# A change to a kernel

A Trainium2 kernel in raw Bass. Each change is traced through the code before it is run; then its result is given, and at the end why.

## The inputs

From the reference program:

~~~python
D_MODEL = 1024
BATCH = 1
SEQ = 512
DEPTH = 1
N_MEM = 256
GM_GROUPS = 4
GM_DIM = 128
GM_CHUNK = 128
GM_WIDTH = GM_GROUPS * GM_DIM
DN_HEADS = 4
DN_DK = 128
DN_DV = 128
DN_CHUNK = 64
CONV_W = 4
DN_QK = DN_HEADS * DN_DK
DN_V = DN_HEADS * DN_DV
MIX_WIDTH = GM_WIDTH + DN_V
D_FF = 4 * D_MODEL
XA_HEADS = 4
XA_DIM = D_MODEL // XA_HEADS
EPS = 1e-6
IN_SIZES = (GM_WIDTH, GM_WIDTH, DN_QK, DN_QK, DN_V, DN_V, DN_HEADS, DN_HEADS)
D_IN = 2 * GM_WIDTH + 2 * DN_QK + 2 * DN_V + 2 * DN_HEADS
CONV_WIDTH = D_MODEL
CONV_K = 3
HEAD_DIM = 64
N_Q_HEADS = 8
N_KV_HEADS = 2
GQA_GROUP = N_Q_HEADS // N_KV_HEADS
WINDOW = 128
BLOCK = WINDOW
ROPE_THETA = 10000.0
Q_WIDTH = N_Q_HEADS * HEAD_DIM
KV_WIDTH = N_KV_HEADS * HEAD_DIM
D_FF_2 = 2816
FFN_CONV_K = 3
EPS_2 = 1e-5
IN_SIZES_2 = (CONV_WIDTH, CONV_WIDTH, CONV_WIDTH, Q_WIDTH, KV_WIDTH, KV_WIDTH, D_MODEL, D_MODEL)
IN_WIDTH = sum(IN_SIZES_2)
IN_SPLITS = tuple(int(c) for c in np.cumsum(IN_SIZES_2)[:-1])
def setup_inputs(seed=0):
    out = dict(first_inputs(seed))
    for name, value in second_inputs(seed + 1).items():
        if name != "x":
            out[name + "_2"] = value
    return out
def setup_inputs(seed=0):
    import zlib
    import numpy as np
    out = dict(_drawn_inputs(seed))
    spreads = {}
    factors = {'gm_ln_g': 7.479,
     'gm_ln_b': 6.807,
     'gm_bs': 5.257,
     'dn_onorm': 5.26,
     'norm_xa': 8.0,
     'norm_mem': 8.0,
     'norm_mix_w_2': 2.923,
     'b_attn_out_2': 43.984,
     'sinks_2': 51.584,
     'norm_ffn_w_2': 13.571,
     'ffn_conv_b_2': 18.792,
     'norm_final_w_2': 8.255,
     'norm_ffn': 7.991,
     'b_in_2': 3.647}
    for name, (base, spread) in spreads.items():
        noise = np.random.default_rng([zlib.crc32(name.encode()), seed]).standard_normal(out[name].shape)
        drawn = base * np.exp(spread * noise) if base else spread * noise
        out[name] = __import__('jax').numpy.asarray(drawn.astype(out[name].dtype))
    for name, factor in factors.items():
        out[name] = (out[name] * factor).astype(out[name].dtype)
    return out
~~~

## The kernel

This version passes the check below. Parts that the changes do not touch are left out, as marked.

~~~python
from contextlib import ExitStack
import numpy as np
import concourse.bass as bass
from concourse import mybir
F32 = mybir.dt.float32
F32R = mybir.dt.float32r
I32 = mybir.dt.int32
ALU = mybir.AluOpType
ACT = mybir.ActivationFunctionType
AXIS_X = mybir.AxisListType.X
P = 128
D = 1024
KT = D // P
S = 512
NC = S // P
M = 256
MC = M // P
H = 4
XD = D // H
XT = XD // P
FF = 4 * D
FT = FF // P
F2T = 2816 // P
TAPS1, TAPS2 = 4, 3
PAD = TAPS1 - 1
EPS, EPS_2 = 1e-6, 1e-5
QH, KVH, HD = 8, 2, 64
QT = QH * HD // P
MASKED = -1e30
FFN_PARTS = [(k, min(k + KT, FT)) for k in range(0, FT, KT)]
FFN2_PARTS = [(k, min(k + KT, F2T)) for k in range(0, F2T, KT)]
SLOTS = 4
LEAD = SLOTS - 1
FRONT = 3
EARLY = 3
WARM = 11
BANKS = 4
A_INPUT, A_MEMORY, A_CROSS, A_FFN, A_SECOND, A_FFN2, A_FINAL, A_LAST = range(8)
B_MIX, B_CROSS, B_FFN, B_CONV, B_ATTN, B_MERGED, B_FFN2 = 0, 1, 2, 6, 7, 8, 9
HALVES = {"down2a": (A_FINAL, slice(0, S // 2)), "down2b": (A_LAST, slice(S // 2, S))}
HALF_OF = dict(HALVES.values())
KEPT = KT
ON_DVE = (A_INPUT, *HALF_OF)
def weight_order():
    out = []
    def add(name, n, k0=0, k1=KT):
        out.append((name, n, k0, k1))
# ... lines 48 to 59 left out
            add(name, n)
    for k0, k1 in FFN_PARTS:
        for n in range(k0, k1):
            add("ffn_w1", n)
        for n in range(KT):
            add("ffn_w2", n, k0, k1)
    for n in range(QT):
        add("q2", n)
    add("k2", 0)
    add("v2", 0)
    for n in range(KT):
        add("cc2", n)
        add("cx2", n)
        add("cb2", n)
    for n in range(KT):
        add("gc2", n)
        add("conv_out2", n)
    for n in range(KT):
        add("ga2", n)
        add("attn_out2", n, 0, QT)
    for n in range(KT):
        add("mix2", n)
# ... lines 82 to 89 left out
VALUE_BLOCKS = KT // 2
WEIGHTS = weight_order()
N_PROJ = len(WEIGHTS)
N_LOADS = N_PROJ - KEPT
FIRST_EXTRA = N_LOADS - (KEPT - SLOTS)
PROJ = {(name, n, k0): j for j, (name, n, k0, k1) in enumerate(WEIGHTS)}
COLUMNS = {}
# ... lines 97 to 104 left out
N_COLUMNS = sum(n for _, n in COLUMNS.values())
ROWS = {}
for _name, _n in (("gm_bs", H * P), ("a_log", H), ("dt_bias", H)):
    ROWS[_name] = (sum(n for _, n in ROWS.values()), _n)
N_ROWS = sum(n for _, n in ROWS.values())
LEVELS = P.bit_length() - 1
EYE, ONES, UPPER, BOUND, BAND = 0, 1, 2, 3, 4
HALF = P // 2
BLOCKS = [slice(r * HALF, (r + 1) * HALF) for r in range(2)]
LEVEL0 = 6
EYE_BLOCKS = LEVELS - 1
N_MATRICES = LEVEL0 + (EYE_BLOCKS + 2) // 2
def constant_matrices():
    j, i = np.indices((P, P))
    before = np.where(i > j, 0.0, MASKED)
    own = np.where(i <= j, 0.0, MASKED)
    out = [np.eye(P), np.ones((P, P)), j <= i, np.where(j <= i, 0.0, MASKED), before, own]
    j, i = j[:, :HALF] % HALF, i[:, :HALF]
    for level in range(LEVELS - 1):
        b = 1 << level
        out.append((i // (2 * b) == j // (2 * b)) & (i // b % 2 == 1) & (j // b % 2 == 0))
    out.append(i == j)
    out.append(np.zeros((P, N_MATRICES * P - sum(m.shape[1] for m in out))))
    return np.concatenate([np.asarray(m, np.float32) for m in out], axis=1)
PAIRS = [(n, g, pair) for n in range(NC) for pair in range(QT // 2) for g in range(KVH)]
PER_BLOCK = KVH * QT // 2
TURNED = QT + 1
def interleave(main, filler, main_steps, filler_steps):
    for i, _ in enumerate(main):
        if (i + 1) * filler_steps // main_steps > i * filler_steps // main_steps:
            next(filler, None)
    for _ in filler:
        pass
def schedule():
    out, done, split = [], set(), [0]
    def add(kind, n=0):
        out.append((kind, n))
    def split_ahead(j):
        while split[0] < min(j + LEAD + 1, N_LOADS) and (split[0] < SLOTS or split[0] - SLOTS in done or (
                split[0] >= FIRST_EXTRA and PROJ["gate2", F2T - 1, 0] in done)):
            add("split", split[0])
            split[0] += 1
    def project(name, n, k0=0, ka=None, kb=None):
        j = PROJ[name, n, k0]
        ka, kb = WEIGHTS[j][2] if ka is None else ka, WEIGHTS[j][3] if kb is None else kb
        if j < FRONT:
            done.add(j)
            return
        split_ahead(j)
        add("mm", (j, ka, kb))
        if kb == WEIGHTS[j][3]:
            done.add(j)
    def first_split(j):
        add("split", j)
        split[0] = j + 1
    aside, convolved, normed_heads = [], [], []
    def halves_and_aside(name, n):
        project(name, n, kb=KT // 2)
        while convolved:
            add("shape", convolved.pop(0))
        if aside:
            aside.pop(0)()
        yield
        project(name, n, ka=KT // 2)
        if aside:
            aside.pop(0)()
    def conv_qkv(n):
        yield from halves_and_aside("qkv", n)
        if n in (0, H):
            yield
        add("conv", n)
        convolved.append(n)
        yield
    def gates():
        project("logits", 0)
        yield
        add("logits")
        yield
        add("rates")
        yield
        add("decays")
        yield
        add("mix_bias")
        yield
    def scaled(h):
        add("norms", h)
        normed_heads.append(h)
# ... lines 192 to 217 left out
    def memory_norm():
        for t in range(KT):
            add("square", (A_MEMORY, t))
        yield
        add("root", A_MEMORY)
        yield
        add("row", A_MEMORY)
# ... lines 225 to 238 left out
    def recurrence():
        for c in range(NC):
            add("fresh", c)
            if c:
                yield
            add("state", c)
            yield
# ... lines 246 to 299 left out
    def beside_recurrence():
        yield from filler
        yield from memory_keys_and_values()
# ... lines 303 to 308 left out
    for _ in memory:
        pass
    def normed(g, t):
        add("stage", (g, t))
        add("square", (g, t))
    def begin_between(tiles, g):
        for (name, n), step in zip(tiles, ("root", "row")):
            project(name, n)
            add(step, g)
# ... lines 318 to 322 left out
    def attend_out(h):
        for d in range(XT):
            add("attend_out", h * XT + d)
            add("b", (B_CROSS, h * XT + d))
# ... lines 327 to 357 left out
    for p, (k0, k1) in enumerate(FFN_PARTS):
        if k1 == FT:
            add("tables")
        for n in range(k0, k1):
            if n >= 2:
                project("ffn_w1", n)
            add("relu", n)
            add("b", (B_FFN + p, n - k0))
        for n in range(KT):
            project("ffn_w2", n, k0)
            add("residual", (("ffn_w2", k0), n))
            if k1 == FT:
                normed(A_SECOND, n)
                add("square2", n)
    begin_between([("q2", n) for n in range(2)], A_SECOND)
    for n in range(TURNED):
        if n >= 2:
            project(*(("q2", n) if n < QT else ("k2", 0)))
        add("leave_q", n)
        if n:
            add("rotate", n - 1)
        if n < QT:
            add("normed", n)
    project("v2", 0)
    add("rotate", QT)
    add("value")
    for n in range(QT, KT):
        add("normed", n)
    def window_attention():
        for g in range(KVH):
            add("scores", g)
        yield
        for count in range(0, len(PAIRS), KVH):
            for g in range(KVH):
                if count + KVH + g < len(PAIRS):
                    add("scores", count + KVH + g)
            yield
            for g in range(KVH):
                add("turn_probs", count + g)
            yield
            if (count + KVH) % PER_BLOCK == 0:
                add("attended", count // PER_BLOCK)
                yield
    def conv_branch():
        for n in range(KT):
            project("cc2", n)
            add("cc", n)
            if n == 0:
                add("value_turn")
            yield
            project("cx2", n)
            add("cx", n)
            yield
            project("cb2", n)
            add("cb", n)
            add("b", (B_CONV, n))
            yield
        for n in range(KT):
            project("gc2", n)
            add("gate_c", n)
            yield
            project("conv_out2", n)
            add("conv_out", n)
            yield
    interleave(conv_branch(), window_attention(), 5 * KT, NC * (2 * QT // 2 + 1) + 1)
    for t in range(QT):
        add("b", (B_ATTN, t))
    for n in range(KT):
        project("ga2", n)
        add("gate_a", n)
        project("attn_out2", n)
# ... lines 429 to 468 left out
SCHEDULE = schedule()
PLACE = {}
# ... lines 471 to 473 left out
    def __init__(self, handle, kind, per):
        self.handle, self.before, self.total = handle, {}, 0
        for n in PLACE[kind]:
            self.before[n] = self.total, per(n)
            self.total += per(n)
    def at(self, n=0, i=None):
        base, count = self.before[n]
        i = count if i is None else i
        assert 1 <= i <= count
        return self, base + i
class Landing:
    def __init__(self, handle):
        self.handle = handle
    def at(self, times=1):
        return self, 16 * times
class Waits:
    def __init__(self, engine):
        self.engine, self.seen = engine, {}
    def wait_ge(self, signal, value):
        if value > self.seen.get(signal, 0):
            self.seen[signal] = value
            self.engine.wait_ge(signal.handle, value)
class Turns:
    def __init__(self, size, table):
        self.slot, self.before = {}, {}
        held, last, at = [None] * size, [None] * size, 0
        for kind, n in SCHEDULE:
# ... lines 501 to 511 left out
def temp_turns(kind, n):
# ... lines 513 to 538 left out
    if kind == "tables":
        return [("+", ("angle", 0)), ("+", ("turns", 0)), ("-", ("angle", 0)), ("-", ("turns", 0))]
    if kind == "relu":
        return [("+", ("relu", n))]
    if kind == "b" and B_FFN <= n[0] < B_CONV:
        return [("-", ("relu", (n[0] - B_FFN) * KT + n[1]))]
    if kind == "rotate":
        return [("+", ("other", n)), ("-", ("other", n))]
    if kind == "value":
        return [("+", ("value", 0))]
    if kind == "value_turn":
        return [("-", ("value", 0))]
    if kind == "cc":
        return [("+", ("cc", n))]
# ... lines 553 to 573 left out
def square_turns(kind, n):
    if kind == "square" and n[1]:
        return [("+", ("square", n)), ("-", ("square", n))]
    if kind == "square2" and n:
        return [("+", ("square2", n)), ("-", ("square2", n))]
    if kind == "shape" and n < 2 * H:
        return [("+", ("unit", n))]
    if kind == "sums":
        return [("-", ("unit", n)), ("-", ("unit", H + n))]
    if kind == "out_square":
        return [(act, ("out", h)) for h in (2 * n, 2 * n + 1) for act in "+-"]
    return []
# ... lines 586 to 596 left out
    if kind in ("row", "rates", "decays", "mix_bias", "sums", "mix", "decay", "turn", "out",
                "value_turn", "turn_probs", "attended"):
# ... lines 599 to 630 left out
TEMPS, SQUARES, SIDES = Turns(5, temp_turns), Turns(2, square_turns), Turns(4, side_turns)
def over_tokens(ap, n):
    return ap.unsqueeze(1).broadcast_to([ap.shape[0], n, ap.shape[1]])
def along(ap, n):
    return ap.unsqueeze(2).broadcast_to([ap.shape[0], ap.shape[1], n])
def chunked(ap):
    return ap.rearrange("p (c d) -> p c d", c=NC)
def heads(ap):
    return ap.rearrange("p (h d) -> p h d", h=H)
def chunk(c):
    return slice(c * P, (c + 1) * P)
def build_program(nc, x_in, mem_in, front_in, weights_in, ws_in, columns_in, rows_in, sinks_in, matrices_in,
                  positions_in, out):
    with ExitStack() as base:
        def sbuf(name, shape, dtype=F32, stack=None):
            return (stack or base).enter_context(nc.sbuf_tensor(name, shape, dtype))
        def semaphore(name):
            return base.enter_context(nc.semaphore(name))
        def signal(name, kind, per=1):
            return Signal(semaphore(name), kind, per if callable(per) else lambda n: per)
        def landing(name):
            return Landing(semaphore(name))
# ... lines 653 to 667 left out
        banks = [base.enter_context(nc.psum_tensor(f"bank{i}", [P, S], F32)) for i in range(8)]
# ... lines 669 to 713 left out
        rope_cos = sbuf("rope_cos", [P, S], stack=second)
        rope_sin = sbuf("rope_sin", [P, S], stack=second)
        q2 = sbuf("q2", [P, QT, S], stack=second)
        k2 = sbuf("k2", [P, S], stack=second)
# ... lines 718 to 733 left out
        def split_weights(j):
            if j < FIRST_EXTRA:
                return w_hi[:, j % SLOTS, :], w_lo[:, j % SLOTS, :]
            at = (j - FIRST_EXTRA) * 2
            return tuple(a[:, at:at + 2, :].rearrange("p t s -> p (t s)") for a in (a_hi, a_lo))
        def column(name, n=0):
            at, size = COLUMNS[name]
            assert n < size
            return columns[:, at + n:at + n + 1]
        def row(name, a=0, b=None):
            at, size = ROWS[name]
            return rows[:, at + a:at + (size if b is None else b)]
        def blocked(bank):
            return bank[:, 0:NC * HALF].rearrange("p (c d) -> p c d", c=NC)
        def by_head(ap):
            return ap.rearrange("p (h c) -> p h c", h=H)
        def by_chunk(ap):
            return ap.rearrange("p (h c) -> p c h", h=H)
        def temp(name, n=0):
            return wide[TEMPS.slot[name, n]][:, PAD:]
        def temp_wide(name, n=0):
            return wide[TEMPS.slot[name, n]]
        def square(name, n):
            return squares[SQUARES.slot[name, n]][:, :]
        def side(name, n=0):
            return banks[BANKS + SIDES.slot[name, n]][:, :]
        def root_of(g):
            return narrow[:, 14 if g == A_LAST else g, :]
        def norms(h):
            return (narrow[:, 7 + h, i * NC:(i + 1) * NC] for i in range(4))
        OUT_ROOT, ROOT_TWO, ROOT_BOTH = (narrow[:, i, :] for i in (11, 12, 13))
# ... lines 765 to 772 left out
        warm_ready = Landing(semaphore("warm_ready"))
# ... lines 774 to 809 left out
        zero_dve = Landing(semaphore("zero_dve"))
# ... lines 811 to 829 left out
        attend_turn_pe, attend_turn_act = signal("attend_turn_pe", "attend_turn", MC), signal("attend_turn_act", "attend_turn", MC)
        attend_out_pe = signal("attend_out_pe", "attend_out")
        gain_dve = signal("gain_dve", "tables")
        tables_dve, tables_act = signal("tables_dve", "tables", 18), signal("tables_act", "tables", 2)
        relu_dve, relu_act = signal("relu_dve", "relu"), signal("relu_act", "relu")
        leave_q_dve, leave_q_act = signal("leave_q_dve", "leave_q"), signal("leave_q_act", "leave_q")
        rotate_act, rotate_dve, rotate_pool = signal("rotate_act", "rotate"), signal("rotate_dve", "rotate"), signal("rotate_pool", "rotate", 2)
        normed_dve = signal("normed_dve", "normed")
        value_dve, value_act = signal("value_dve", "value"), signal("value_act", "value")
        value_turn_pe, value_turn_act = signal("value_turn_pe", "value_turn"), signal("value_turn_act", "value_turn")
        scores_pe, scores_dve, scores_act, scores_pool = (
            signal("scores_pe", "scores"), signal("scores_dve", "scores", 7), signal("scores_act", "scores", 3), signal("scores_pool", "scores"))
        turn_probs_pe, turn_probs_act = signal("turn_probs_pe", "turn_probs"), signal("turn_probs_act", "turn_probs")
# ... lines 843 to 853 left out
        def multiplied(name, n, k0=0):
            j = PROJ[name, n, k0]
            return mm_pe.at((j, mm_from[j], WEIGHTS[j][3]))
# ... lines 857 to 870 left out
        def full(name, n, k0=0):
            return banks[PROJ[name, n, k0] % BANKS][:, :]
        def value_bank(half, c):
            return banks[(PROJ["xa_wv", 0, 0] + 2 * half + c) % BANKS][:, :]
        RESIDUALS = ["w_out", "xa_wo", *(("ffn_w2", k0) for k0, _ in FFN_PARTS), "mix2", *(("down2", k0) for k0, _ in FFN2_PARTS[:-1])]
        BEFORE_STAGE = {A_CROSS: "w_out", A_FFN: "xa_wo", A_SECOND: ("ffn_w2", FFN_PARTS[-1][0]), A_FFN2: "mix2",
                        **{g: (name, FFN2_PARTS[-1][0]) for name, (g, _) in HALVES.items()}}
        def stage_source(g, t):
            if g == A_INPUT:
                return x0[:, t, :], column("norm_mix", t), x_tile_landed[t].at()
            if g == A_MEMORY:
                return mem_x[:, t, :], column("norm_mem", t), mem_landed.at()
            gain = {A_CROSS: column("norm_xa", t), A_FFN: column("norm_ffn", t), A_SECOND: gain12[:, t:t + 1],
                    A_FFN2: column("norm_ffn2", t), A_FINAL: column("norm_final2", t), A_LAST: column("norm_final2", t)}[g]
            return xs[:, t, HALF_OF.get(g, slice(0, S))], gain, residual_dve.at((BEFORE_STAGE[g], t))
        def a_free(g):
            return {A_MEMORY: ("gate", H - 1), A_CROSS: ("xa_wv", KT - 1), A_FFN: ("xa_wq", KT - 1),
                    A_SECOND: ("ffn_w1", FT - 1), A_FFN2: ("ga2", KT - 1)}[g]
# ... lines 889 to 902 left out
        def merged_slot(n):
            return (n + QT) % KT
        def b_slot(g, n):
            return merged_slot(n) if g == B_MERGED else n
# ... lines 907 to 920 left out
        OPERAND = {"qkv": A_INPUT, "logits": A_INPUT, "gu": A_INPUT, "gv": A_INPUT, "gate": A_INPUT, "xa_wk": A_MEMORY,
# ... lines 922 to 924 left out
        def b_generation(name, k0):
            if name in ("ffn_w2", "down2", *HALVES):
                return (B_FFN if name == "ffn_w2" else B_FFN2) + k0 // KT
            return {"w_out": B_MIX, "xa_wo": B_CROSS, "conv_out2": B_CONV, "attn_out2": B_ATTN, "mix2": B_MERGED}[name]
        def temp_free(name, n=0):
# ... lines 930 to 934 left out
                return b_dve.at((B_FFN + i // KT, i % KT))
            if what == "y":
                return b_dve.at((B_FFN2 + i // KT, i % KT))
            return {"buf": lambda: conv_dve.at(i), "acc": lambda: shape_act.at(i, 1), "logits": lambda: rates_pe.at(),
                    "v": lambda: statistics_pe.at(i), "normed": lambda: mix_dve.at(i), "cum": lambda: strict_pool.at(i),
                    "mem_sum": lambda: root_pe.at(A_MEMORY), "out": lambda: out_dve.at(i),
                    "angle": lambda: tables_dve.at(), "turns": lambda: tables_dve.at(), "other": lambda: rotate_pool.at(i),
                    "value": lambda: value_turn_pe.at(), "cc": lambda: cx_dve.at(i), "cx": lambda: b_dve.at((B_CONV, i)),
                    "cb": lambda: cb_dve.at(i), "gate_c": lambda: conv_out_dve.at(i), "gate_a": lambda: attn_out_dve.at(i),
                    "up": lambda: up_dve.at(i), "g": lambda: gated_dve.at(i)}[what]()
        def square_free(name, n):
            held = SQUARES.before[name, n]
            if held is None:
                return None
            what, i = held
            if what == "square":
                return square_dve.at(i) if i[0] in ON_DVE else square_pool.at(i)
            if what == "square2":
                return square2_pool.at(i)
            return sums_pe.at(i % H) if what == "unit" else out_square_pe.at(i // 2, i % 2 + 1)
# ... lines 955 to 972 left out
        def rstd_used(g):
            return {A_CROSS: lambda: gate_dve.at(H - 1), A_FFN: lambda: query_dve.at(KT - 1), A_SECOND: lambda: relu_dve.at(FT - 1),
                    A_FFN2: lambda: gate_a_dve.at(KT - 1)}[g]()
        SUM_BEFORE = {A_CROSS: A_INPUT, A_FFN: A_CROSS, A_SECOND: A_FFN, A_FFN2: A_SECOND, A_FINAL: A_FFN2, A_LAST: A_FFN2}
        def summed(g):
            return square_dve.at((g, KT - 1)) if g in ON_DVE else square_pool.at((g, KT - 1))
        def window(count):
            n, g, pair = PAIRS[count]
            halves = 1 if n == 0 else 2
            return n, g, pair, halves, P * halves, slice(g * HD, (g + 1) * HD)
        def tensor_program(pe):
            q = Waits(pe)
            def column_sums(to, what, last_signal):
                for c in range(to.shape[1]):
                    t = pe.matmul(to[:, c:c + 1], what[:, chunk(c)], ones[:, 0:1], start=True, stop=True)
                if last_signal is not None:
                    t.then_inc(last_signal.handle, 1)
            def spread(to, columns_of, last_signal):
                for c in range(to.shape[1] // P):
                    t = pe.matmul(to[:, chunk(c)], columns_of[:, c:c + 1].broadcast_to([P, P]), eye, start=True, stop=True)
                t.then_inc(last_signal.handle, 1)
            def wait_side(name, n=0):
                free = side_free(name, n)
                if free:
                    q.wait_ge(*free)
# ... lines 998 to 1000 left out
            for kind, n in SCHEDULE:
# ... lines 1002 to 1277 left out
                    q.wait_ge(*value_act.at())
                    wait_side("value_turn")
                    for c in range(NC):
                        t = pe.transpose(side("value_turn")[:, chunk(c)], temp("value")[:, chunk(c)], eye)
                    t.then_inc(value_turn_pe.handle, 1)
                elif kind == "scores" and n % KVH == 0:
                    q.wait_ge(*rotate_pool.at(QT))
                    for g in range(KVH):
                        wait_side("scores", n + g)
                    for i in range(2):
                        for count in range(n, n + KVH):
                            block, g, pair, halves, width, part = window(count)
                            b = side("scores", count)[:, 0:2 * width].rearrange("p (h k) -> p h k", h=2)
                            t = pe.matmul(b[:, i, :], q2[part, 2 * pair + i, chunk(block)], k2[part, (block + 1) * P - width:(block + 1) * P],
                                          start=True, stop=True)
                            if i == 1:
                                t.then_inc(scores_pe.handle, 1)
                elif kind == "turn_probs":
                    block, g, pair, halves, width, part = window(n)
                    s = scores2[n % (2 * KVH)][:, 0:2 * width].rearrange("p (h k) -> p h k", h=2)
                    b = side("turn_probs", n)[:, 0:2 * width].rearrange("p (a h q) -> p a h q", a=halves, h=2)
# ... lines 1299 to 1316 left out
        def scalar_program(act):
# ... lines 1318 to 1323 left out
            for kind, n in SCHEDULE:
# ... lines 1325 to 1366 left out
                elif kind == "square2":
                    q.wait_ge(*residual_dve.at((BEFORE_STAGE[A_SECOND], n)))
                    if n:
                        free = square_free("square2", n)
# ... lines 1371 to 1495 left out
                elif kind == "tables":
                    free = temp_free("angle")
                    if free:
                        q.wait_ge(*free)
                    act.dma_start(temp("angle").bitcast(I32), positions_in.partition_broadcast(P)).then_inc(pos_landed.handle, 16)
                    for i, to in enumerate((rope_sin, rope_cos)):
                        q.wait_ge(*tables_dve.at(0, 10 + 8 * i))
                        act.activation(to[:, :], to[:, :], ACT.Sin).then_inc(tables_act.handle, 1)
                elif kind == "relu":
                    q.wait_ge(*relu_dve.at(n))
                    act.activation(temp("relu", n), temp("relu", n), ACT.Square).then_inc(relu_act.handle, 1)
                elif kind == "leave_q":
                    to = q2[:, n, :] if n < QT else k2[:, :]
                    q.wait_ge(*leave_q_dve.at(n))
                    act.activation(to, to, ACT.Identity, bias=column("b_q", n) if n < QT else column("b_k")).then_inc(leave_q_act.handle, 1)
                elif kind == "rotate":
                    to, other = q2[:, n, :] if n < QT else k2[:, :], temp("other", n)
# ... lines 1513 to 1516 left out
                    for at in range(0, P, HD):
                        low, high = slice(at, at + HD // 2), slice(at + HD // 2, at + HD)
                        act.activation(other[low, :], to[high, :], ACT.Copy, scale=-1.0)
                        t = act.activation(other[high, :], to[low, :], ACT.Copy)
                    t.then_inc(rotate_act.handle, 1)
                elif kind == "value":
                    q.wait_ge(*value_dve.at())
# ... lines 1524 to 1536 left out
                    act.activation(sink, sink, ACT.Exp).then_inc(scores_act.handle, 1)
                elif kind == "turn_probs":
                    block, g, pair, halves, width, part = window(n)
                    q.wait_ge(*turn_probs_pe.at(n))
                    if n >= PER_BLOCK:
                        q.wait_ge(*attended_pe.at(n // PER_BLOCK - 1))
                    q.wait_ge(*normed_dve.at(KT - 1))
                    act.activation(probs2_t[g][:, 0:halves, 2 * pair:2 * pair + 2, :],
                                   side("turn_probs", n)[:, 0:2 * width].rearrange("p (a h q) -> p a h q", a=halves, h=2),
                                   ACT.Copy).then_inc(turn_probs_act.handle, 1)
                elif kind == "cx":
                    q.wait_ge(*cx_dve.at(n, 1))
                    act.activation(temp("cx", n), temp("cx", n), ACT.Identity, bias=column("b_cx", n)).then_inc(cx_act.handle, 1)
# ... lines 1550 to 1567 left out
        def vector_program(dve):
# ... lines 1569 to 1572 left out
            def wait_temp(name, n=0):
                free = temp_free(name, n)
                if free:
                    q.wait_ge(*free)
            def leave(to, name, n, k0=0, scale=rstd, width=S):
                q.wait_ge(*multiplied(name, n, k0))
                if scale is rstd:
                    g = OPERAND[name]
                    q.wait_ge(*row_act.at(g, 1))
                else:
                    q.wait_ge(*row_act.at(A_MEMORY))
                return dve.tensor_tensor(to, full(name, n, k0)[0:to.shape[0], 0:width], scale[0:to.shape[0], 0:width], ALU.mult)
            def taps(acc, buf, count, weight, done, n, first):
                for i in range(count - 1):
                    q.wait_ge(*done.at(n, first + i))
                    at = PAD - (count - 1) + i
                    dve.scalar_tensor_tensor(acc, buf[:, at:at + S], weight(i), acc, ALU.mult, ALU.add).then_inc(done.handle, 1)
            q.wait_ge(*columns_landed.at())
            for kind, n in SCHEDULE:
# ... lines 1592 to 1699 left out
                elif kind == "normalise":
                    mean_var, bank, normed = ln_mean[n % 2], side("statistics", n), temp("normed", n)
                    wait_temp("normed", n)
                    q.wait_ge(*statistics_pool.at(n))
                    for c in range(NC):
# ... lines 1705 to 1707 left out
                elif kind == "mix":
# ... lines 1709 to 1714 left out
                    q.wait_ge(*mix_dve.at(n, 1))
                    dve.tensor_tensor(y_a[:, n, :], y_a[:, n, :], normed, ALU.mult).then_inc(mix_dve.handle, 1)
                elif kind == "gate":
                    leave(gate[:, n, :], "gate", n).then_inc(gate_dve.handle, 1)
# ... lines 1719 to 1821 left out
                elif kind == "residual":
# ... lines 1823 to 1829 left out
                    elif what == ("down2", 0) or what == "mix2":
                        q.wait_ge(*(normed_dve.at(t) if what == "mix2" else residual_dve.at(("mix2", t))))
                    else:
                        q.wait_ge(*residual_dve.at((RESIDUALS[RESIDUALS.index(what) - 1], t)))
# ... lines 1834 to 1854 left out
                elif kind == "tables":
# ... lines 1856 to 1861 left out
                    limit = float(np.nextafter(np.float32(np.pi), np.float32(0)))
                    wait_temp("turns")
                    q.wait_ge(*pos_landed.at())
                    dve.tensor_copy(turns, angle.bitcast(I32)).then_inc(tables_dve.handle, 1)
                    q.wait_ge(*tables_dve.at(0, 1))
                    dve.tensor_scalar(angle, turns, column("inv_freq"), None, ALU.mult).then_inc(tables_dve.handle, 1)
                    q.wait_ge(*root_pe.at(A_FFN))
                    at = 2
                    for to, quarter in ((rope_sin, 0.0), (rope_cos, 0.25)):
                        q.wait_ge(*tables_dve.at(0, at))
                        dve.tensor_scalar(turns, angle, float(1 / (2 * np.pi)), quarter, ALU.mult, ALU.add).then_inc(tables_dve.handle, 1)
                        q.wait_ge(*tables_dve.at(0, at + 1))
                        dve.tensor_scalar(turns, turns, magic, None, ALU.add).then_inc(tables_dve.handle, 1)
                        q.wait_ge(*tables_dve.at(0, at + 2))
                        dve.tensor_scalar(turns, turns, magic, None, ALU.subtract).then_inc(tables_dve.handle, 1)
                        q.wait_ge(*tables_dve.at(0, at + 3))
                        dve.scalar_tensor_tensor(to[:, :], turns, -two_pi[0], angle, ALU.mult, ALU.add).then_inc(tables_dve.handle, 1)
                        for i, part in enumerate(two_pi[1:]):
                            q.wait_ge(*tables_dve.at(0, at + 4 + i))
                            dve.scalar_tensor_tensor(to[:, :], turns, -part, to[:, :], ALU.mult, ALU.add).then_inc(tables_dve.handle, 1)
                        q.wait_ge(*tables_dve.at(0, at + 6))
                        dve.tensor_scalar(to[:, :], to[:, :], float(quarter * 2 * np.pi), limit, ALU.add, ALU.min).then_inc(tables_dve.handle, 1)
                        q.wait_ge(*tables_dve.at(0, at + 7))
                        dve.tensor_scalar(to[:, :], to[:, :], -limit, None, ALU.max).then_inc(tables_dve.handle, 1)
                        at += 8
                elif kind == "relu":
# ... lines 1888 to 1890 left out
                    dve.scalar_tensor_tensor(temp("relu", n), full("ffn_w1", n), 0.0, rstd[:, :], ALU.max, ALU.mult).then_inc(relu_dve.handle, 1)
                elif kind == "leave_q":
                    if n < QT:
                        leave(q2[:, n, :], "q2", n).then_inc(leave_q_dve.handle, 1)
                    else:
                        leave(k2[:, :], "k2", 0).then_inc(leave_q_dve.handle, 1)
                elif kind == "rotate":
                    other = temp("other", n)
                    q.wait_ge(*rotate_act.at(n))
                    q.wait_ge(*tables_act.at())
                    dve.tensor_tensor(other, other, rope_sin[:, :], ALU.mult).then_inc(rotate_dve.handle, 1)
                elif kind == "normed":
                    q.wait_ge(*row_act.at(A_SECOND, 2))
                    q.wait_ge(*stage_act.at((A_SECOND, n)))
                    q.wait_ge(*square_act.at((A_SECOND, n)))
                    q.wait_ge(*square2_act.at(n))
                    dve.scalar_tensor_tensor(xs[:, n, :], xs[:, n, :], column("norm_final", n), rstd1[:, :], ALU.mult, ALU.mult
                                             ).then_inc(normed_dve.handle, 1)
                elif kind == "value":
                    wait_temp("value")
                    leave(temp("value"), "v2", 0).then_inc(value_dve.handle, 1)
                elif kind == "scores":
                    block, g, pair, halves, width, part = window(n)
                    s = scores2[n % (2 * KVH)][:, 0:2 * width].rearrange("p (h k) -> p h k", h=2)
                    b = side("scores", n)[:, 0:2 * width].rearrange("p (h k) -> p h k", h=2)
                    biggest, bias, total, sink, inverse = (soft2[n % (2 * KVH)][:, i, :] for i in range(5))
                    own_sinks = sinks[:, g * QT + 2 * pair:g * QT + 2 * pair + 2]
                    q.wait_ge(*scores_pe.at(n))
                    if n >= 2 * KVH:
                        q.wait_ge(*turn_probs_pe.at(n - 2 * KVH))
                        q.wait_ge(*scores_pool.at(n - 2 * KVH))
                    q.wait_ge(*normed_dve.at(KT - 1))
                    dve.scalar_tensor_tensor(s, b, HD ** -0.5, over_tokens(band[:, 2 * P - width:2 * P], 2), ALU.mult, ALU.add
                                             ).then_inc(scores_dve.handle, 1)
                    q.wait_ge(*scores_dve.at(n, 1))
                    dve.reduce_max(biggest, s, AXIS_X).then_inc(scores_dve.handle, 1)
                    q.wait_ge(*scores_dve.at(n, 2))
                    dve.tensor_tensor(biggest, biggest, own_sinks, ALU.max).then_inc(scores_dve.handle, 1)
# ... lines 1929 to 1936 left out
                elif kind == "attended":
                    q.wait_ge(*attended_pe.at(n))
                    dve.tensor_copy(q2[:, :, chunk(n)], side("attended", n).rearrange("p (h q) -> p h q", h=QT)).then_inc(attended_dve.handle, 1)
                elif kind == "cc":
                    wait_temp("cc", n)
# ... lines 1942 to 1962 left out
                elif kind == "conv_out":
                    q.wait_ge(*multiplied("conv_out2", n))
                    q.wait_ge(*gate_c_act.at(n))
                    q.wait_ge(*normed_dve.at(KT - 1))
                    dve.tensor_tensor(merged[:, n, :], full("conv_out2", n), temp("gate_c", n), ALU.mult).then_inc(conv_out_dve.handle, 1)
                elif kind == "gate_a":
# ... lines 1969 to 1999 left out
        def pool_program(pool):
            q = Waits(pool)
            def power(ap, signal_of):
                q.wait_ge(*first_matrices_landed.at())
                pool.tensor_tensor(ap, ap, column("minus_half").broadcast_to([P, ap.shape[1]]), ALU.pow).then_inc(signal_of.handle, 1)
            q.wait_ge(*columns_landed.at())
            for kind, n in SCHEDULE:
                if kind == "square" and n[1] and n[0] not in ON_DVE:
# ... lines 2008 to 2010 left out
                    q.wait_ge(*(square_act.at((g, 0)) if t == 1 else square_pool.at((g, t - 1))))
                    pool.tensor_tensor(total, total, square("square", n)[:, 0:total.shape[1]], ALU.add).then_inc(square_pool.handle, 1)
                elif kind == "logits":
                    q.wait_ge(*consts_landed.at(4))
                    pool.affine_select(out=ws[:, :, :], in_=ws[:, :, :], pattern=[[0, H], [1, P]], compare_op=ALU.is_ge, fill=0.0,
                                       base=0, channel_multiplier=-1).then_inc(ws_pool.handle, 1)
                elif kind == "square2" and n:
                    q.wait_ge(*square2_act.at(n))
                    q.wait_ge(*(square2_act.at(0) if n == 1 else square2_pool.at(n - 1)))
                    pool.tensor_tensor(square_sum2[:, :], square_sum2[:, :], square("square2", n), ALU.add).then_inc(square2_pool.handle, 1)
                elif kind == "root":
                    one = root_of(n)[:, 0:MC if n in (A_MEMORY, *HALF_OF) else NC]
                    q.wait_ge(*root_dve.at(n, 1))
                    power(one, root_pool)
                    if n == A_SECOND:
                        q.wait_ge(*root_dve.at(n, 4))
                        power(ROOT_TWO[:, 0:NC], root_pool)
                        q.wait_ge(*root_pool.at(n, 2))
                        pool.tensor_tensor(ROOT_BOTH[:, 0:NC], one, ROOT_TWO[:, 0:NC], ALU.mult).then_inc(root_pool.handle, 1)
                elif kind == "sums":
                    q_square, k_square, k_inverse, k_norm = norms(n)
                    q.wait_ge(*sums_dve.at(n))
                    q.wait_ge(*first_matrices_landed.at())
                    pool.tensor_tensor(k_inverse, k_square, column("minus_half").broadcast_to([P, NC]), ALU.pow).then_inc(sums_pool.handle, 1)
                elif kind == "statistics":
                    q.wait_ge(*statistics_dve.at(n))
                    power(ln_mean[n % 2][:, :, 1], statistics_pool)
                elif kind == "strict":
# ... lines 2039 to 2044 left out
                    q.wait_ge(*strict_pe.at(n))
                    pool.tensor_tensor(qh, qh, chunked(temp("cum", n)), ALU.mult).then_inc(strict_pool.handle, 1)
                elif kind == "level_y" and n[1] < LEVELS - 2:
                    h, level = n
                    if level == 1:
                        q.wait_ge(*strict_dve.at(h, 6))
                    else:
                        q.wait_ge(*level_y_pe.at((h, level - 1), 1))
                    pool.tensor_tensor(level_b[h % 2][(level + 1) % 2][:, :, :], strict_b[h % 2][:, :, :],
                                       over_tokens(half_matrix(level + 1), NC), ALU.mult).then_inc(level_y_pool.handle, 1)
                elif kind == "state" and n < NC - 2:
                    q.wait_ge(*state_dve.at(n))
                    pool.tensor_tensor(memory_d[:, :, :], memory_s[:, :, :], along(by_head(TOTAL_EXP)[:, :, n + 1], P), ALU.mult
                                       ).then_inc(state_pool.handle, 1)
                elif kind == "out_root":
                    q.wait_ge(*out_root_dve.at())
                    power(OUT_ROOT, out_root_pool)
                elif kind == "b" and n[0] == B_MIX and n[1] < H:
                    g, i = n
                    q.wait_ge(*b_act.at(n))
                    pool.tensor_tensor(b_lo[:, i, :], y_a[:, i, :], b_hi[:, i, :].bitcast(F32), ALU.subtract).then_inc(b_pool.handle, 1)
                elif kind == "rotate":
                    to = q2[:, n, :] if n < QT else k2[:, :]
                    q.wait_ge(*rotate_act.at(n))
                    q.wait_ge(*tables_act.at())
                    pool.tensor_tensor(to, to, rope_cos[:, :], ALU.mult).then_inc(rotate_pool.handle, 1)
                    q.wait_ge(*rotate_dve.at(n))
                    q.wait_ge(*rotate_pool.at(n, 1))
                    pool.tensor_tensor(to, to, temp("other", n), ALU.add).then_inc(rotate_pool.handle, 1)
                elif kind == "scores":
                    block, g, pair, halves, width, part = window(n)
                    s = scores2[n % (2 * KVH)][:, 0:2 * width].rearrange("p (h k) -> p h k", h=2)
                    q.wait_ge(*scores_dve.at(n))
                    pool.tensor_tensor(s, s, along(soft2[n % (2 * KVH)][:, 4, :], width), ALU.mult).then_inc(scores_pool.handle, 1)
        def sync_program(sp):
            q = Waits(sp)
            def load_weights(j):
                size = (WEIGHTS[j][3] - WEIGHTS[j][2]) * P
                sp.dma_start(raw[:, j % SLOTS, 0:size], weights_in[j - FRONT, :, 0:size]).then_inc(raw_landed[j % SLOTS].handle, 16)
# ... lines 2084 to 2116 left out
def tiled(w):
    k, n = w.shape
    return w.reshape(k // P, P, n // P, P).transpose(2, 0, 1, 3)
def value_blocks(w):
    halves = w.reshape(VALUE_BLOCKS, 2, P, 2, S).transpose(3, 0, 1, 2, 4)
    return halves.reshape(KT, 2, P, VALUE_BLOCKS, P).transpose(0, 1, 3, 2, 4).reshape(KT, KT, P, P)
def paired_heads(w, axis):
    shape = list(w.shape)
    parts = shape[:axis] + [KVH, QT, HD] + shape[axis + 1:]
    return np.swapaxes(w.reshape(parts), axis, axis + 1).reshape(shape)
def kernel(**inputs):
# ... lines 2128 to 2133 left out
    at = np.cumsum([0, D, D, D, QH * HD, KVH * HD, KVH * HD, D, D])
# ... lines 2135 to 2142 left out
        "q2": tiled(paired_heads(q, 1)), "k2": tiled(k), "v2": tiled(v), "gc2": tiled(gc), "ga2": tiled(ga),
# ... lines 2144 to 2150 left out
    def cols(vector):
        return vector.reshape(-1, P).T
    taps = lambda w: np.concatenate([cols(w[i]) for i in range(w.shape[0])], axis=1)
    inv_freq = (10000.0 ** (-np.arange(0, HD, 2, dtype=np.float32) / HD)).astype(np.float32)
    constant = {"inv_freq": np.tile(inv_freq, P // len(inv_freq))[:, None],
# ... lines 2156 to 2183 left out
    args = [nc.dram_tensor(name, v.shape, mybir.dt.from_np(v.dtype), kind="ExternalInput").ap()
            for name, v in arrays.items()]
    out = nc.dram_tensor("out", (KT, P, S), F32, kind="ExternalOutput").ap()
# ... lines 2187 to 2190 left out
~~~

## The check

Each version is built for the chip and then run in the instruction-level simulator with its race detector on. The run must end, and the outputs must be finite and agree with the reference within bounds. A version can fail by a data race, a semaphore race, a deadlock, NaN or inf, wrong values, a read of memory that it has not written, or a refusal by the build. The simulator fills memory that was never written with NaN and refuses most reads of bytes that still belong to an earlier tile.

## Change 1, to the kernel above

~~~diff
--- before.py
+++ after.py
@@ -63,9 +63,9 @@
             add("ffn_w1", n)
         for n in range(KT):
             add("ffn_w2", n, k0, k1)
+    add("k2", 0)
     for n in range(QT):
         add("q2", n)
-    add("k2", 0)
     add("v2", 0)
     for n in range(KT):
         add("cc2", n)
@@ -369,20 +369,21 @@
             if k1 == FT:
                 normed(A_SECOND, n)
                 add("square2", n)
-    begin_between([("q2", n) for n in range(2)], A_SECOND)
-    for n in range(TURNED):
-        if n >= 2:
-            project(*(("q2", n) if n < QT else ("k2", 0)))
+    begin_between([("k2", 0), ("q2", 0)], A_SECOND)
+    turned = [QT, *range(QT)]
+    for i, n in enumerate(turned):
+        if i >= 2:
+            project("q2", n)
         add("leave_q", n)
-        if n:
-            add("rotate", n - 1)
-        if n < QT:
-            add("normed", n)
+        if i:
+            add("rotate", turned[i - 1])
+        if i >= 2:
+            add("turned", turned[i - 2])
+    add("rotate", turned[-1])
+    add("turned", turned[-2])
     project("v2", 0)
-    add("rotate", QT)
     add("value")
-    for n in range(QT, KT):
-        add("normed", n)
+    add("turned", turned[-1])
     def window_attention():
         for g in range(KVH):
             add("scores", g)
@@ -410,6 +411,7 @@
             yield
             project("cb2", n)
             add("cb", n)
+            add("normed", n)
             add("b", (B_CONV, n))
             yield
         for n in range(KT):
@@ -543,7 +545,9 @@
     if kind == "b" and B_FFN <= n[0] < B_CONV:
         return [("-", ("relu", (n[0] - B_FFN) * KT + n[1]))]
     if kind == "rotate":
-        return [("+", ("other", n)), ("-", ("other", n))]
+        return [("+", ("other", n))]
+    if kind == "turned":
+        return [("-", ("other", n))]
     if kind == "value":
         return [("+", ("value", 0))]
     if kind == "value_turn":
@@ -833,7 +837,7 @@
         tables_dve, tables_act = signal("tables_dve", "tables", 18), signal("tables_act", "tables", 2)
         relu_dve, relu_act = signal("relu_dve", "relu"), signal("relu_act", "relu")
         leave_q_dve, leave_q_act = signal("leave_q_dve", "leave_q"), signal("leave_q_act", "leave_q")
-        rotate_act, rotate_dve, rotate_pool = signal("rotate_act", "rotate"), signal("rotate_dve", "rotate"), signal("rotate_pool", "rotate", 2)
+        rotate_act, rotate_dve, turned_dve = signal("rotate_act", "rotate"), signal("rotate_dve", "turned"), signal("turned_dve", "turned", 2)
         normed_dve = signal("normed_dve", "normed")
         value_dve, value_act = signal("value_dve", "value"), signal("value_act", "value")
         value_turn_pe, value_turn_act = signal("value_turn_pe", "value_turn"), signal("value_turn_act", "value_turn")
@@ -938,7 +942,7 @@
             return {"buf": lambda: conv_dve.at(i), "acc": lambda: shape_act.at(i, 1), "logits": lambda: rates_pe.at(),
                     "v": lambda: statistics_pe.at(i), "normed": lambda: mix_dve.at(i), "cum": lambda: strict_pool.at(i),
                     "mem_sum": lambda: root_pe.at(A_MEMORY), "out": lambda: out_dve.at(i),
-                    "angle": lambda: tables_dve.at(), "turns": lambda: tables_dve.at(), "other": lambda: rotate_pool.at(i),
+                    "angle": lambda: tables_dve.at(), "turns": lambda: tables_dve.at(), "other": lambda: turned_dve.at(i),
                     "value": lambda: value_turn_pe.at(), "cc": lambda: cx_dve.at(i), "cx": lambda: b_dve.at((B_CONV, i)),
                     "cb": lambda: cb_dve.at(i), "gate_c": lambda: conv_out_dve.at(i), "gate_a": lambda: attn_out_dve.at(i),
                     "up": lambda: up_dve.at(i), "g": lambda: gated_dve.at(i)}[what]()
@@ -1281,7 +1285,8 @@
                         t = pe.transpose(side("value_turn")[:, chunk(c)], temp("value")[:, chunk(c)], eye)
                     t.then_inc(value_turn_pe.handle, 1)
                 elif kind == "scores" and n % KVH == 0:
-                    q.wait_ge(*rotate_pool.at(QT))
+                    q.wait_ge(*turned_dve.at(QT))
+                    q.wait_ge(*turned_dve.at(2 * window(n)[2] + 1))
                     for g in range(KVH):
                         wait_side("scores", n + g)
                     for i in range(2):
@@ -1540,7 +1545,6 @@
                     q.wait_ge(*turn_probs_pe.at(n))
                     if n >= PER_BLOCK:
                         q.wait_ge(*attended_pe.at(n // PER_BLOCK - 1))
-                    q.wait_ge(*normed_dve.at(KT - 1))
                     act.activation(probs2_t[g][:, 0:halves, 2 * pair:2 * pair + 2, :],
                                    side("turn_probs", n)[:, 0:2 * width].rearrange("p (a h q) -> p a h q", a=halves, h=2),
                                    ACT.Copy).then_inc(turn_probs_act.handle, 1)
@@ -1894,11 +1898,15 @@
                         leave(q2[:, n, :], "q2", n).then_inc(leave_q_dve.handle, 1)
                     else:
                         leave(k2[:, :], "k2", 0).then_inc(leave_q_dve.handle, 1)
-                elif kind == "rotate":
-                    other = temp("other", n)
+                elif kind == "turned":
+                    other, to = temp("other", n), q2[:, n, :] if n < QT else k2[:, :]
                     q.wait_ge(*rotate_act.at(n))
                     q.wait_ge(*tables_act.at())
                     dve.tensor_tensor(other, other, rope_sin[:, :], ALU.mult).then_inc(rotate_dve.handle, 1)
+                    dve.tensor_tensor(to, to, rope_cos[:, :], ALU.mult).then_inc(turned_dve.handle, 1)
+                    q.wait_ge(*rotate_dve.at(n))
+                    q.wait_ge(*turned_dve.at(n, 1))
+                    dve.tensor_tensor(to, to, other, ALU.add).then_inc(turned_dve.handle, 1)
                 elif kind == "normed":
                     q.wait_ge(*row_act.at(A_SECOND, 2))
                     q.wait_ge(*stage_act.at((A_SECOND, n)))
@@ -1919,7 +1927,6 @@
                     if n >= 2 * KVH:
                         q.wait_ge(*turn_probs_pe.at(n - 2 * KVH))
                         q.wait_ge(*scores_pool.at(n - 2 * KVH))
-                    q.wait_ge(*normed_dve.at(KT - 1))
                     dve.scalar_tensor_tensor(s, b, HD ** -0.5, over_tokens(band[:, 2 * P - width:2 * P], 2), ALU.mult, ALU.add
                                              ).then_inc(scores_dve.handle, 1)
                     q.wait_ge(*scores_dve.at(n, 1))
@@ -2063,14 +2070,6 @@
                     g, i = n
                     q.wait_ge(*b_act.at(n))
                     pool.tensor_tensor(b_lo[:, i, :], y_a[:, i, :], b_hi[:, i, :].bitcast(F32), ALU.subtract).then_inc(b_pool.handle, 1)
-                elif kind == "rotate":
-                    to = q2[:, n, :] if n < QT else k2[:, :]
-                    q.wait_ge(*rotate_act.at(n))
-                    q.wait_ge(*tables_act.at())
-                    pool.tensor_tensor(to, to, rope_cos[:, :], ALU.mult).then_inc(rotate_pool.handle, 1)
-                    q.wait_ge(*rotate_dve.at(n))
-                    q.wait_ge(*rotate_pool.at(n, 1))
-                    pool.tensor_tensor(to, to, temp("other", n), ALU.add).then_inc(rotate_pool.handle, 1)
                 elif kind == "scores":
                     block, g, pair, halves, width, part = window(n)
                     s = scores2[n % (2 * KVH)][:, 0:2 * width].rearrange("p (h k) -> p h k", h=2)
~~~

### Trace

1. The hunks in order.
 - weight_order: k2 moves ahead of the q2 tiles, so PROJ indices and bank numbers `j % BANKS` shift.
 - schedule: turning order becomes `[QT, 0, 1, 2, 3]`, with a new kind "turned"; the eight "normed" steps leave this section.
 - conv_branch: `add("normed", n)` goes after `add("cb", n)`.
 - temp_turns: temp "other" is taken at "rotate" and given up at "turned".
 - Signals: rotate_pool goes, rotate_dve counts "turned", and turned_dve counts two per "turned".
 - temp_free: "other" is freed by turned_dve.
 - PE scores: two waits on turned_dve.
 - ACT turn_probs: the normed wait goes.
 - DVE: the branch "turned" does sine, cosine and add on q2/k2.
 - DVE scores: the normed wait goes.
 - Pool: the rotate branch goes.

2. Weight order against use. WEIGHTS has k2, q2_0..q2_3, v2. `begin_between([("k2", 0), ("q2", 0)], A_SECOND)` projects k2, adds root, projects q2_0, adds row. The loop then runs i=2,3,4 with n=1,2,3 and projects q2_1, q2_2, q2_3; v2 follows. Use order equals list order, so `split_ahead` stays monotone. k2, like q2, has the default range 0..KT, so `for (name, n), step in zip(...)` takes it without change. `evacuated` is left out; `full` and `multiplied` look up PROJ by name, so the printed users follow the shift.

3. The emitted sequence:
 - leave_q 4
 - leave_q 0, rotate 4
 - leave_q 1, rotate 0, turned 4
 - leave_q 2, rotate 1, turned 0
 - leave_q 3, rotate 2, turned 1
 - rotate 3, turned 2, v2, value, turned 3

 Each of five tiles is left, rotated and turned exactly once. For n=QT both leave_q branches pick k2 (`n < QT else k2`). k2 is now written first: `leave` waits on the k2 product and on `row_act.at(g, 1)` with g = A_SECOND, the same guard that q2_0 had as the first write.

4. Temp slots. Does "other" overflow five slots? After rotate 0, others 4 and 0 are held; turned 4 frees one. Later peaks are again two, and at "value" the held temps are other 3 and value. Angle and turns were released at "tables", and relu temps at their "b" steps. Five slots hold this. A reuse of an "other" slot waits `turned_dve.at(i)`, whose step is always earlier in the schedule, so no cycle arises from reuse.

5. Signal values. PLACE["turned"] is 4,0,1,2,3, giving turned_dve bases 0,2,4,6,8. `turned_dve.at(4)` is 2, `.at(1)` is 6, `.at(3)` is 10. rotate_dve is 1 for n=4 up to 5 for n=3. rotate_act runs in the same order. Does any old wait assume QT last? PE formerly used `rotate_pool.at(QT)` to cover all tiles; now QT is only 2, which alone would be too weak. The second wait `turned_dve.at(2 * window(n)[2] + 1)` uses the pair (third item). For n=0, pair 0, tile 1: value 6, covering k2, q2_0, q2_1. For n=2, pair 1, tile 3: value 10, covering all. The matmuls read `2 * pair + i` with i in 0,1, so they read tiles 0,1 or 2,3. Each read is covered, including the odd count n+1, which has the same pair.

6. The new DVE block. `q.wait_ge(*rotate_act.at(n))` precedes both products. ACT's rotate reads `to` and writes `other`, with the increment on the last of four activations; the skill page on PSUM states ScalarE's queue is strict FIFO, the Trainium skill's "Engine vs sequencer instructions". So the cosine write of `to` cannot pass ACT's reads, and ACT's bias write of `to` is earlier still on ACT. The sine and cosine products touch different tiles. The Trainium skill, in its VectorE page, warns that the drain does not make a same-engine read-after-write safe; here `rotate_dve.at(n)` and `turned_dve.at(n, 1)` are both waited on before the add. All operands are fp32 SBUF starting at partition 0, so no cross-quadrant pair appears. rope tables are covered by `tables_act.at()`.

7. Can turned_dve be met by the wrong increments? All ten come from DVE in program order: cosine n, add n, cosine n+1. Cosine n+1 sits behind add n on the same engine. The wait for an add's value is even and for a cosine odd, so each names one place in that single stream.

8. Deadlock around the turning. DVE turned 4 waits ACT rotate 4, which sits behind ACT leave_q 0, which needs DVE leave_q 0, issued before turned 4. Last trip: DVE runs turned 2, value, turned 3; value needs v2 from PE, and PE projects v2 before any scores. PE scores n=2 wants 10, reached by turned 3 without any PE scores. No cycle.

9. Later writes to q2. "attended" overwrites `q2[:, :, chunk(n)]` after `attended_pe.at(n)`. That is behind the block's probabilities and so behind its pair 1 scores, which waited for 10. All adds are finished by then, and the block's score reads too.

10. The moved normed. DVE runs cb n, normed n, then b (B_CONV, n). Its waits, row_act, stage_act, square_act and square2_act for A_SECOND, all belong to earlier steps, so it never blocks on later work. conv_out waits `normed_dve.at(KT - 1)`, but the second loop of conv_branch starts after all eight cb steps, so normed 7 precedes conv_out 0 on DVE. The residual mix2 waits `normed_dve.at(t)`, later again. conv_branch still yields 40 times, so interleave's counts stand.

11. Were the removed normed waits needed? Left in place, DVE scores 0 would wait on normed 7, issued later on the same queue, so the removals are required by the move. What did they protect? turn_probs writes probs2_t and scores writes scores2; normed reads xs and rstd1. If either buffer shared bytes with rstd1, normed would now read spoiled data. The allocations of scores2, probs2_t, xs and rstd1 are left out. Sizes give a hint: scores2 is four tiles of up to 2 KiB a partition and probs2_t two of 4 KiB, while merged (KT·S floats, 16 KiB) has the same wait. rstd1 is one [P, S] row of 2 KiB, and xs must survive until mix2. All three cannot lie wholly on normed's own operands; for some of them a blanket guard for the end of the earlier phase may be the explanation.

12. Does that phase guard survive another way? DVE scores wait on scores_pe, behind `turned_dve`, behind leave on `row_act.at(A_SECOND, 1)`. turn_probs on ACT follows turn_probs_pe, behind the scores. Row A_SECOND lies after the second-norm sums, so earlier work is still ordered. Only bytes that normed itself reads would lose protection, and no printed line places these buffers there.

13. Remaining users. No printed line still names rotate_pool, and the Pool "scores" branch does not depend on rotate.

14. Weighing. The turning, its counts, temps and order all close. The riskiest change is normed reading rstd1 and xs after scores and turn_probs have begun; step 12's chain orders the earlier phase, and only an unseen overlap with rstd1 could make it a race. The forecast is a pass, with a data race as the runner-up.

Verdict before the run: it passes the check (chance of passing: 73 in 100).

### Result

The version passed the check. It also gave the right result on a Trainium2 chip.

## Why change 1 passed

A near version deadlocked:

~~~text
DeadlockException: Deadlock detected!
simulate(): machine quiescent with 39 timeline(s) still parked — deadlock:
  core 0 I-10699: parked on SemWait { wait: SyncWait { sync_type: semaphore, id: 232, ant_name: Some("scores_dve"), wait_mode: sem_ge_imm, wait_value: Some(4), wait_reg: None }, receive_overhead_ns: 8 }
  core 0 I-12955: parked on SemWait { wait: SyncWait { sync_type: semaphore, id: 226, ant_name: Some("normed_dve"), wait_mode: sem_ge_imm, wait_value: Some(8), wait_reg: None }, receive_overhead_ns: 7 }
[cut]
~~~

From that version to this one:

~~~diff
--- before.py
+++ after.py
@@ -1928,5 +1928,4 @@
                         q.wait_ge(*turn_probs_pe.at(n - 2 * KVH))
                         q.wait_ge(*scores_pool.at(n - 2 * KVH))
-                    q.wait_ge(*normed_dve.at(KT - 1))
                     dve.scalar_tensor_tensor(s, b, HD ** -0.5, over_tokens(band[:, 2 * P - width:2 * P], 2), ALU.mult, ALU.add
                                              ).then_inc(scores_dve.handle, 1)
~~~

The easiest place to break was the move of `add("normed", n)` into `conv_branch`, one step behind each `add("cb", n)`. `interleave` makes its first call of `window_attention` after two conv steps, so `scores` 0 and 1 come before `normed` 0, and all eight `normed` steps follow them on the vector engine.

The rule, from the code: an engine program cannot wait for a count that its own later instructions supply. `normed_dve` is raised only in the vector program's `normed` branch, one per step. A wait for `normed_dve.at(KT - 1)`, value 8, ahead of `scores` 0 can never be met.

The near version kept exactly that line. Its message shows an instruction parked on `normed_dve` at 8, likely the vector engine at `scores` 0. Another is parked on `scores_dve` at 4, likely the scalar engine waiting for that tile's fourth count. The one-line deletion separates the two versions. In the kernel before the change the same wait was safe, because all `normed` steps stood before `window_attention`.

The later consumers keep their waits: `conv_out`, whose loop starts after `cb` 7, waits for all eight, and `mix2`'s `residual` waits for its own tile, `normed_dve.at(t)`. The scores' inputs are held by `q.wait_ge(*turned_dve.at(2 * window(n)[2] + 1))`: value 6 for pair 0 and 10 for pair 1.

The trace in hindsight. Step 11 decided it: "DVE scores 0 would wait on normed 7, issued later on the same queue", which is the near version's deadlock. Step 10 gave the other half, that `normed` 7 precedes `conv_out` 0. Recounted, the `turned_dve` values 2, 6 and 10 and the 40 yields stand.

Steps 11 and 12 rested on allocations left out: that `scores2` and `probs2_t` do not share bytes with `rstd1` or `xs` was inferred from sizes. The simulator run with the race detector found no such conflict, and the separate chip run gave the right result. Step 2 left `evacuated` unseen; the pass bears out that the new tile order suits it.

To carry over. When a step is moved later in a schedule shared by in-order engine programs, list every wait on its signal and check that none now stands ahead of the increments it needs, on the same engine or through a cycle of waits with another engine. For each wait removed, check what else still orders the accesses it guarded.
